# A change to a kernel

A Trainium2 kernel in Tile. Each change is traced through the code before it is run; then its result is given, and at the end why.

## The inputs

From the reference program:

~~~python
D_MODEL = 1024
BATCH = 1
SEQ = 256
DEPTH = 2
MEM_LEN = 256
CONV_CH = D_MODEL // 4
CONV_WIDTH = 31
CONV_PAD = (CONV_WIDTH - 1) // 2
DIFF_HEADS = 4
DIFF_W = D_MODEL // 2
DIFF_DV = DIFF_W // DIFF_HEADS
DIFF_DH = DIFF_DV // 2
DIFF_QK_W = DIFF_HEADS * 2 * DIFF_DH
MEM_HEADS = 4
MEM_W = D_MODEL // 4
MEM_DH = MEM_W // MEM_HEADS
MIX_W = CONV_CH + DIFF_W + MEM_W
IN_W = 2 * CONV_CH + 2 * DIFF_QK_W + DIFF_W + MEM_W
D_FF = 4 * D_MODEL
N_BUCKETS = 32
MAX_DISTANCE = 128
Q_BLOCK = 128
ALPHA = (2.0 * DEPTH) ** 0.25
BETA = (8.0 * DEPTH) ** -0.25
LN_EPS = 1e-5
DEPTH_2 = 1
CHUNK = 64
EPS = 1e-6
ATTN_HEADS = 16
HEAD_DIM = 64
Q_RANK = 256
KV_RANK = 128
IDX_HEADS = 16
IDX_DIM = 64
TOPK_MAX = 256
NUM_BUCKETS = 32
D_INNER = 2 * D_MODEL
SSD_HEADDIM = 64
SSD_HEADS = D_INNER // SSD_HEADDIM
SSD_GROUPS = 8
D_STATE = 128
CONV_W = 4
CONV_DIM = D_INNER + 2 * SSD_GROUPS * D_STATE
D_FF_2 = -(-8 * D_MODEL // (3 * 256)) * 256
IN_COLS = int(sum(IN_SIZES))
def setup_inputs(seed=0):
    out = dict(first_inputs(seed))
    for name, value in second_inputs(seed + 1).items():
        if name != "x":
            out[name + "_2"] = value
    return out
def setup_inputs(seed=0):
    import zlib
    import numpy as np
    out = dict(_drawn_inputs(seed))
    spreads = {}
    factors = {'conv_b': 7.12,
     'conv_ln_g': 8.0,
     'conv_ln_b': 8.0,
     'lambda_q1': 3.715,
     'lambda_k1': 3.048,
     'lambda_q2': 4.105,
     'lambda_k2': 4.213,
     'diff_norm_g': 8.0,
     'post_norm_mix_2': 3.797,
     'pre_norm_ffn_2': 2.833,
     'post_norm_ffn_2': 4.113,
     'q_norm_2': 5.859,
     'kv_norm_2': 8.0,
     'rel_bias_2': 4.253,
     'kidx_norm_2': 6.589,
     'conv_b_2': 8.0,
     'd_skip_2': 3.568,
     'ssd_norm_2': 4.002}
    for name, (base, spread) in spreads.items():
        noise = np.random.default_rng([zlib.crc32(name.encode()), seed]).standard_normal(out[name].shape)
        drawn = base * np.exp(spread * noise) if base else spread * noise
        out[name] = __import__('jax').numpy.asarray(drawn.astype(out[name].dtype))
    for name, factor in factors.items():
        out[name] = (out[name] * factor).astype(out[name].dtype)
    return out
~~~

## The kernel

This version passes the check below. Parts that the changes do not touch are left out, as marked.

~~~python
import math
from contextlib import ExitStack
import numpy as np
import concourse.bass as bass
import concourse.tile as tile
from concourse import mybir
from concourse.masks import make_identity
from concourse._compat import with_exitstack
import concourse._compat as _compat
def _quiet(msg, *args, **kwargs):
    pass
_compat.warn_once_per_call_stack = _quiet
_compat.log.warn_once_per_call_stack = _quiet
try:
    import concourse.bass as _b
    _b.log.warn_once_per_call_stack = _quiet
except Exception:
    pass
F32 = mybir.dt.float32
F32R = mybir.dt.float32r
BF16 = mybir.dt.bfloat16
I32 = mybir.dt.int32
AF = mybir.ActivationFunctionType
OP = mybir.AluOpType
AX = mybir.AxisListType
D = 1024
S = 256
NT = S // 128
KD = D // 128
DEPTH = 2
ALPHA = (2.0 * DEPTH) ** 0.25
LN_EPS = 1e-5
IN_W = 2304
D_FF = 4096
IN_COLS = 8688
RAW, SPLIT, CUT = 2, 4, 1024
STARTS = [0, 1, 2, 3, 4, 5, 6, 7, 8, 12, 16, 23, 32, 46, 64, 91]
def bucket_of(rel):
    n = abs(rel)
    return max(i for i in range(16) if n >= STARTS[i]) + (16 if rel > 0 else 0)
# ... lines 41 to 45 left out
    step = np.zeros((32, 4, 32), np.float32)
# ... lines 47 to 53 left out
    shp = np.zeros((128, 448), np.float32)
# ... lines 55 to 63 left out
    def cols(w, c0, n=256, k=8, k0=0):
        return w[128 * k0:128 * (k0 + k), c0:c0 + n].reshape(k, 128, n).transpose(1, 0, 2)
    def rows(w, i):
        return w[256 * i:256 * i + 256].reshape(2, 128, -1).transpose(1, 0, 2)
# ... lines 68 to 114 left out
COLS = [[("b_in", 36), ("conv_b", 4), ("diff_norm_g", 2), ("conv_b_2", 32), ("ssd_norm_2", 16), ("c_2", 8), ("q_norm_2", 2),
# ... lines 116 to 119 left out
COL_AT = {}
# ... lines 121 to 125 left out
ROWS = ["lambda_q1", "lambda_k1", "lambda_q2", "lambda_k2", "dt_bias_2", "a_log_2", "d_skip_2"]
# ... lines 127 to 129 left out
    wts = np.zeros((len(units), 128, 2048), np.float32)
# ... lines 131 to 146 left out
def unit_shapes():
    u = weight_units(lambda n, l: np.broadcast_to(np.float32(0), SHAPES[n]))
    return {k: (i, v.shape) for i, (k, v) in enumerate(u.items())}
SHAPES = {"w_mem_kv": (D, 512), "w_in": (D, IN_W), "w_out": (D, D), "w_up": (D, D_FF), "w_down": (D_FF, D),
          "w_in_2": (D, IN_COLS), "w_qidx_2": (256, 1024), "w_uq_2": (256, 2048), "w_uv_2": (16, 128, 64),
          "w_o_attn_2": (D, D), "w_o_ssd_2": (2048, D), "w_out_2": (D, D), "w_ffn_in_2": (D, 5632), "w_ffn_out_2": (2816, D)}
UNITS = unit_shapes()
def dram(ap, offset, dims):
    return bass.AP(tensor=ap.tensor, offset=ap.offset + offset, ap=dims)
class Kernel:
    def __init__(self, ctx, tc, a, out, dump=None):
        self.ctx, self.tc, self.nc, self.a, self.out = ctx, tc, tc.nc, a, out
        self.dump = dump or (lambda name, ap: None)
        self.pools = {}
        pool = self.pool(ctx)
        self.cst = pool("cst", 1)
        self.wts = pool("wts", 4)
        self.xp = pool("xp", 2)
        self.sm = pool("sm", 6)
        self.ps = pool("ps", 2, space=bass.MemoryType.PSUM)
        self.scr = pool("scr", 1, space=bass.MemoryType.DRAM)
    def pool(self, ctx):
        return lambda name, bufs, **kw: ctx.enter_context(self.tc.tile_pool(name=name, bufs=bufs, **kw))
    def ring(self, pool, **bufs):
        for tag, n in bufs.items():
            self.pools[tag] = (pool, n)
    def new(self, tag, shape, dt=F32):
        pool, n = self.pools[tag]
        return pool.tile(list(shape), dt, tag=tag, name=tag, bufs=n)
    def pair(self, tag, shape):
        return [self.new(tag, shape, F32R) for _ in range(2)]
    def small(self, n, dt=F32):
        return self.sm.tile([128, n], dt, tag=f"sm{n}", name=f"sm{n}", bufs=4 if n > 32 else 6)
    def acc(self, shape=(128, 512)):
        return self.ps.tile(list(shape), F32, tag="acc", name="acc", bufs=4)
    def mm(self, shape=(128, 2, 256)):
        return self.ps.tile(list(shape), F32, tag="mm", name="mm", bufs=2)
    def tr(self, shape=(128, 4, 128)):
        return self.ps.tile(list(shape), F32, tag="tr", name="tr", bufs=2)
    def weight(self, *key, lo_on=None, cut=CUT, parts=1):
# ... lines 187 to 190 left out
        raw = self.wts.tile([128, n], F32, tag="raw", name="raw", bufs=RAW)
# ... lines 192 to 194 left out
        hi = self.wts.tile(shape, F32R, tag="hi", name="hi", bufs=SPLIT)
        lo = self.wts.tile(shape, F32R, tag="lo", name="lo", bufs=SPLIT)
# ... lines 197 to 202 left out
    def mm3(self, out, l, r, start, stop):
        t = self.nc.tensor
        t.matmul(out=out, lhsT=l[0], rhs=r[0], start=start, stop=False)
        t.matmul(out=out, lhsT=l[0], rhs=r[1], start=False, stop=False)
        t.matmul(out=out, lhsT=l[1], rhs=r[0], start=False, stop=stop)
    def ws_unit(self, w, xT, p):
        nk = w[0].shape[1]
        for c in range(w[0].shape[-1] // 128):
            for k in range(nk):
                self.mm3(p[:, c, :], [q[:, k, 128 * c:128 * c + 128] for q in w], [q[:, k, :] for q in xT], k == 0, k == nk - 1)
    def tok_unit(self, w, xT, p, t):
        nk = w[0].shape[1]
        for k in range(nk):
            self.mm3(p, [q[:, k, 128 * t:128 * t + 128] for q in xT], [q[:, k, :] for q in w], k == 0, k == nk - 1)
    def tok_halves(self, ws, xT, p, t):
        for h in range(2):
            for k in range(4):
                self.mm3(p, [q[:, 4 * h + k, 128 * t:128 * t + 128] for q in xT], [q[:, k, :] for q in ws[h]],
                         h == 0 and k == 0, h == 1 and k == 3)
    def down(self, acc, xT, ks, w, t, first, last):
        for j, k in enumerate(ks):
            for c in range(2):
                self.mm3(acc[c], [q[:, k, 128 * t:128 * t + 128] for q in xT], [q[:, j, 512 * c:512 * c + 512] for q in w],
                         first and j == 0, last and j == len(ks) - 1)
    def rsqrt(self, v, n):
        vec = self.nc.vector
        y, t, u = self.small(n), self.small(n), self.small(n)
        self.nc.gpsimd.tensor_tensor(out=y, in0=v, in1=self.mhalf[:, 0:n], op=OP.pow)
        vec.tensor_tensor(out=t, in0=y, in1=y, op=OP.mult)
        vec.scalar_tensor_tensor(out=t, in0=t, scalar=-0.5, in1=v, op0=OP.mult, op1=OP.mult)
        vec.scalar_tensor_tensor(out=u, in0=t, scalar=1.5, in1=y, op0=OP.add, op1=OP.mult)
        return u
    def rms(self, ss, n, scale, eps):
        v = self.small(n)
        self.nc.vector.tensor_scalar(out=v, in0=ss, scalar1=scale, scalar2=eps, op0=OP.mult, op1=OP.add)
        return self.rsqrt(v, n)
    def ln_stats(self, parts, eps):
        vec = self.nc.vector
        st = self.small(6 * len(parts))
        for i, x in enumerate(parts):
            vec.bn_stats(out=st[:, 6 * i:6 * i + 6], in_=x)
        mv = self.small(2)
        vec.bn_aggr(out=mv, in_=st.rearrange("p (n s) -> p n s", n=len(parts)))
        v = self.small(1)
        vec.tensor_scalar(out=v, in0=mv[:, 1:2], scalar1=eps, scalar2=None, op0=OP.add)
        return mv, self.rsqrt(v, 1)
    def transposes(self, x, n):
        p = self.tr((128, n, 128))
        for i in range(n):
            self.nc.tensor.transpose(out=p[:, i, :], in_=x[:, i * 128:i * 128 + 128], identity=self.ident)
        return p
    def split(self, hi, lo, src):
        self.nc.scalar.activation(hi, src, AF.Copy)
        self.nc.vector.tensor_tensor(out=lo, in0=src, in1=hi.bitcast(F32), op=OP.subtract)
    def split_t(self, x, pair, k, t):
        p = self.transposes(x, 4)
        s = (slice(None), slice(k, k + 4), slice(128 * t, 128 * t + 128))
        self.split(pair[0][s], pair[1][s], p)
    def layer_norm(self, z, g, b, xT, t):
        vec = self.nc.vector
        h = [slice(0, 512), slice(512, 1024)]
        mv, r = self.ln_stats([z[:, s] for s in h], LN_EPS)
        for s in h:
            vec.scalar_tensor_tensor(out=z[:, s], in0=z[:, s], scalar=mv[:, 0:1], in1=g[:, s], op0=OP.subtract, op1=OP.mult)
        for i, s in enumerate(h):
            vec.scalar_tensor_tensor(out=z[:, s], in0=z[:, s], scalar=r, in1=b[:, s], op0=OP.mult, op1=OP.add)
            if xT is not None:
                self.split_t(z[:, s], xT, 4 * i, t)
    def row(self, ap, offset, n=D, eng=None):
        t = self.new("row", [128, n])
        (eng or self.nc.sync).dma_start(out=t, in_=dram(ap, offset, [[0, 128], [1, n]]))
        return t
    def col(self, name, i=0):
        tile_, n = COL_AT[name]
        return self.cols[:, tile_, n + i:n + i + 1]
    def constants(self):
        nc, vec, a, cst = self.nc, self.nc.vector, self.a, self.cst
        self.ident = cst.tile([128, 128], F32, name="ident")
        make_identity(nc, self.ident)
        self.mhalf = cst.tile([128, 8], F32, name="mhalf")
        nc.gpsimd.memset(self.mhalf, -0.5)
        self.shp = cst.tile([128, 448], F32, name="shp")
        self.cols = cst.tile([128, 4, 128], F32, name="cols")
    def columns(self):
        nc, vec, a, cst = self.nc, self.nc.vector, self.a, self.cst
        rows = self.new("t2", [128, 4, 128])
        nc.gpsimd.dma_start(out=rows, in_=a["cols"])
        p = self.transposes(rows.rearrange("p a b -> p (a b)"), 4)
        vec.tensor_copy(self.cols, p)
        self.scaled = cst.tile([128, 36], F32, name="scaled")
        vec.tensor_scalar(out=self.scaled, in0=self.cols[:, 0, 0:36], scalar1=0.125, scalar2=None, op0=OP.mult)
        self.dg = cst.tile([128, 2], F32, name="dg")
        brow = cst.tile([128, 96], F32, name="brow")
        nc.gpsimd.dma_start(out=brow, in_=dram(a["rows"], 512, [[0, 128], [1, 96]]))
        lam = self.new("t2", [128, 512])
        nc.gpsimd.dma_start(out=lam, in_=dram(a["rows"], 0, [[0, 128], [1, 512]]))
        nc.gpsimd.dma_start(out=self.shp, in_=a["shp"])
        self.dtb, self.al, self.dskip = brow[:, 0:32], brow[:, 32:64], brow[:, 64:96]
        pr = lam.rearrange("p (i j l d) -> p i j l d", i=2, j=2, l=2)
        e = self.small(4)
        vec.tensor_tensor(out=pr[:, :, 0], in0=pr[:, :, 0], in1=pr[:, :, 1], op=OP.mult)
        for i in range(2):
            vec.tensor_reduce(out=e[:, 2 * i:2 * i + 2], in_=pr[:, i, 0], axis=AX.X, op=OP.add)
        nc.scalar.activation(e, e, AF.Exp)
        self.nlam = cst.tile([128, 2], F32, name="nlam")
        vec.tensor_tensor(out=self.nlam, in0=e[:, 2:4], in1=e[:, 0:2], op=OP.subtract)
        for l in range(DEPTH):
            lam_init = 0.8 - 0.6 * math.exp(-0.3 * l)
            vec.tensor_scalar(out=self.nlam[:, l:l + 1], in0=self.nlam[:, l:l + 1], scalar1=-lam_init, scalar2=None, op0=OP.add)
            vec.tensor_scalar(out=self.dg[:, l:l + 1], in0=self.col("diff_norm_g", l), scalar1=1.0 - lam_init, scalar2=None, op0=OP.mult)
    def toeplitz(self):
        nc, a = self.nc, self.a
        hot = self.new("t2", [32, 512])
        nc.gpsimd.dma_start(out=hot, in_=a["hot"][:, 0:512])
        rb = self.cst.tile([32, 4], F32, name="rb")
        nc.gpsimd.dma_start(out=rb, in_=a["rel_bias"])
        p = self.mm((128, 512))
        nc.tensor.matmul(out=p[0:4, :], lhsT=rb, rhs=hot, start=True, stop=True)
        e = self.new("t2", [4, 512])
        nc.scalar.activation(e, p[0:4, :], AF.Copy)
        d = self.scr.tile([4, 512], F32, name="off")
        nc.gpsimd.dma_start(out=d, in_=e)
        rep = self.scr.tile([128, 2048], F32, name="off_rep")
        nc.gpsimd.dma_start(out=rep, in_=dram(d, 0, [[0, 128], [1, 2048]]))
        self.toep = self.b1.tile([128, 4, 384], F32, name="toep")
        nc.gpsimd.dma_start(out=self.toep, in_=dram(rep, 127, [[2047, 128], [512, 4], [1, 384]]))
    def load(self):
        nc, a = self.nc, self.a
        self.memT = self.pair("mh", [128, KD, S])
        ms = []
        for t in range(NT):
            m = self.new("s", [128, D])
            for h in range(2):
                nc.sync.dma_start(out=m[:, 512 * h:512 * h + 512], in_=a["mem"][0, t * 128:t * 128 + 128, 512 * h:512 * h + 512])
                self.split_t(m[:, 512 * h:512 * h + 512], self.memT, 4 * h, t)
            if t == 0:
                wv = self.weight("mem", 0, 1, parts=2)
        wk = self.weight("mem", 0, 0)
        self.x = []
        for t in range(NT):
            x = self.xp.tile([128, D], F32, name="x", tag="x")
            nc.sync.dma_start(out=x, in_=a["x"][0, t * 128:t * 128 + 128, :])
            self.x.append(x)
        g, b = self.row(a["emb_ln_g"], 0), self.row(a["emb_ln_b"], 0)
        self.xT = self.pair("xT", [128, KD, S])
        for t in range(NT):
            self.layer_norm(self.x[t], g, b, self.xT, t)
        self.kmT = self.b1.tile([128, 2, 2, S], F32, name="kmT")
        self.vm = self.b1.tile([128, 2, 2, 256], F32, name="vm")
        self.mem_kv(0, wk, wv)
        self.mem_kv(1, *[self.weight("mem", 1, i) for i in range(2)])
    def mem_kv(self, l, wk, wv):
        nc = self.nc
        p = self.mm()
        for t in range(NT):
            self.tok_unit(wv, self.memT, p[:, t, :], t)
        nc.scalar.activation(self.vm[:, l], p, AF.Copy)
        p = self.mm()
        self.ws_unit(wk, self.memT, p)
        nc.scalar.activation(self.kmT[:, l], p, AF.Copy)
    def conv_in(self, l):
        nc, vec, act = self.nc, self.nc.vector, self.nc.scalar
        bias = self.new("t2", [128, 512])
        nc.gpsimd.dma_start(out=bias, in_=dram(self.a["lay"], 1536 * l + 1024, [[0, 128], [1, 512]]))
        self.u = u = self.b1.tile([128, 2, 286], F32, name="u")
# ... lines 368 to 379 left out
    def chan(self, l, nm, c0, dst, bias, scale, **kw):
        for h in range(dst.shape[1] // 2):
            p = self.mm()
            self.ws_unit(self.weight(nm, l, h, **kw), self.xT, p)
            for c in range(2):
                self.nc.scalar.activation(dst[:, 2 * h + c, :], p[:, c, :], AF.Identity, bias=bias(18 * l + c0 + 2 * h + c), scale=scale)
    def values(self, l):
        nc, vec = self.nc, self.nc.vector
        ws = [self.weight("v", l, h, lo_on=nc.gpsimd) for h in range(2)]
        for t in range(NT):
            p = self.mm((128, 512))
            self.tok_halves(ws, self.xT, p, t)
            vec.tensor_tensor(out=self.v[t], in0=p, in1=self.cln[:, 512:1024], op=OP.add)
    def conv(self, l):
        vec, u = self.nc.vector, self.u
        self.cy = self.b1.tile([128, 2, 256], F32, name="cy")
        for c in range(2):
            y = self.cy[:, c, :]
            tap = lambda j: self.col("conv_w", 62 * l + 2 * j + c)
            vec.tensor_scalar(out=y, in0=u[:, c, 0:256], scalar1=tap(0), scalar2=self.col("conv_b", 2 * l + c), op0=OP.mult, op1=OP.add)
            for j in range(1, 31):
                vec.scalar_tensor_tensor(out=y, in0=u[:, c, j:j + 256], scalar=tap(j), in1=y, op0=OP.mult, op1=OP.add)
    def softmax_parts(self, s, mx, n):
        nm, sums = self.small(n), self.small(n)
        self.nc.vector.tensor_scalar(out=nm, in0=mx, scalar1=-1.0, scalar2=None, op0=OP.mult)
        for i in range(n):
            self.nc.scalar.activation(s[:, i, :], s[:, i, :], AF.Exp, bias=nm[:, i:i + 1], scale=1.0, accum_out=sums[:, i:i + 1])
        return sums
    def diff_scores(self, l, t, hp):
        nc, vec, act, pe = self.nc, self.nc.vector, self.nc.scalar, self.nc.tensor
# ... lines 410 to 427 left out
        vec.reciprocal(out=r, in_=sums)
        vec.tensor_scalar(out=c2, in0=r, scalar1=self.nlam[:, l:l + 1], scalar2=None, op0=OP.mult)
        return s, r, c2
    def diff_values(self, l, t, hp, s, r, c2):
        nc, vec, act, pe = self.nc, self.nc.vector, self.nc.scalar, self.nc.tensor
# ... lines 433 to 435 left out
        at = self.new("t2", [128, 2, 256])
# ... lines 437 to 455 left out
        vec.tensor_tensor(out=o, in0=po, in1=r[:, :, None].to_broadcast([128, 4, 128]), op=OP.mult)
        p = self.transposes(o.rearrange("p a b -> p (a b)"), 4)
        hi, lo = (q[:, 2:6, 128 * t:128 * t + 128] for q in self.mixT)
        act.activation(hi, p, AF.Identity, scale=self.dg[:, l:l + 1])
        vec.scalar_tensor_tensor(out=lo, in0=p, scalar=self.dg[:, l:l + 1], in1=hi.bitcast(F32), op0=OP.mult, op1=OP.subtract)
    def mem_attention(self, l, t):
        nc, vec, act, pe = self.nc, self.nc.vector, self.nc.scalar, self.nc.tensor
# ... lines 463 to 471 left out
        vec.tensor_scalar(out=nm, in0=mx, scalar1=-1.0, scalar2=None, op0=OP.mult)
# ... lines 473 to 476 left out
        vec.reciprocal(out=r, in_=sums)
# ... lines 478 to 489 left out
        vec.tensor_tensor(out=o.rearrange("p (i f) d -> p i f d", f=2), in0=po.rearrange("p (i f) d -> p i f d", f=2),
                          in1=rv[:, :, :, None].to_broadcast([128, 2, 2, 64]), op=OP.mult)
# ... lines 492 to 494 left out
    def conv_out(self, l, t):
        nc, vec, act, cln = self.nc, self.nc.vector, self.nc.scalar, self.cln
# ... lines 497 to 502 left out
        vec.scalar_tensor_tensor(out=z, in0=pf, scalar=mv[:, 0:1], in1=cln[:, 0:256], op0=OP.subtract, op1=OP.mult)
        vec.scalar_tensor_tensor(out=z, in0=z, scalar=r, in1=cln[:, 256:512], op0=OP.mult, op1=OP.add)
        act.activation(th, z, AF.Tanh, scale=0.5)
        vec.scalar_tensor_tensor(out=z, in0=th, scalar=1.0, in1=z, op0=OP.add, op1=OP.mult)
        p2 = self.transposes(z, 2)
        s = (slice(None), slice(0, 2), slice(128 * t, 128 * t + 128))
        hi, lo = self.mixT[0][s], self.mixT[1][s]
        act.activation(hi, p2, AF.Copy, scale=0.5)
        vec.scalar_tensor_tensor(out=lo, in0=p2, scalar=0.5, in1=hi.bitcast(F32), op0=OP.mult, op1=OP.subtract)
    def close(self, t, acc, alpha, g, b, xT):
        vec, z = self.nc.vector, self.x[t]
        for c in range(2):
            s = slice(512 * c, 512 * c + 512)
            if alpha is None:
                vec.tensor_tensor(out=z[:, s], in0=acc[c], in1=z[:, s], op=OP.add)
            else:
                vec.scalar_tensor_tensor(out=z[:, s], in0=z[:, s], scalar=alpha, in1=acc[c], op0=OP.mult, op1=OP.add)
        self.layer_norm(z, g, b, xT, t)
    def mixer_ops(self, l):
        nc, vec, gp, a = self.nc, self.nc.vector, self.nc.gpsimd, self.a
        self.cln = self.row(a["lay"], 1536 * l)
        self.v = [self.b1.tile([128, 512], F32, name="v", tag=f"v{t}") for t in range(NT)]
        self.kT = self.new("kq", [128, 4, S])
        self.qT = self.new("kq", [128, 4, S])
        self.qmT = self.b1.tile([128, 2, S], F32, name="qmT")
        self.conv_in(l)
        eighth = lambda c: self.scaled[:, c:c + 1]
        self.chan(l, "k", 8, self.kT, lambda c: self.col("b_in", c), 1.0)
        self.chan(l, "q", 4, self.qT, eighth, 0.125)
        self.mixT = self.pair("mh", [128, KD, S])
        d = [(0, 0), (0, 1), (1, 0), (1, 1)]
        st = self.diff_scores(l, 0, 0)
        self.values(l)
        for n, (t, hp) in enumerate(d):
            if n < 3:
                nxt = self.diff_scores(l, *d[n + 1])
            self.diff_values(l, t, hp, *st)
            st = nxt
            if n == 0:
                self.chan(l, "qm", 16, self.qmT, eighth, 0.125, lo_on=gp)
            if n % 2:
                self.mem_attention(l, t)
            for m in range(2):
                self.position_bias_part(8 * l + 2 * n + m)
        bo = self.row(a["b_out"], D * l)
        for t in range(NT):
            gp.tensor_scalar(out=self.x[t], in0=self.x[t], scalar1=ALPHA, scalar2=None, op0=OP.mult)
            gp.tensor_tensor(out=self.x[t], in0=self.x[t], in1=bo, op=OP.add)
        order = (1, 2, 3, 0)
        ws = [self.weight("out", l, i, lo_on=gp) for i in order[:2]]
        self.conv(l)
        ws += [self.weight("out", l, i) for i in order[2:]]
# ... lines 555 to 557 left out
    def layer(self, l):
        nc, vec, act, a = self.nc, self.nc.vector, self.nc.scalar, self.a
        order, ws = self.mixer_ops(l)
        g, b = self.row(a["ln1_g"], D * l), self.row(a["ln1_b"], D * l)
        xT = self.pair("xT", [128, KD, S])
        for t in range(NT):
            acc = [self.acc(), self.acc()]
            for n, i in enumerate(order):
                self.down(acc, self.mixT, (2 * i, 2 * i + 1), ws[n], t, n == 0, n == 3)
            self.close(t, acc, None, g, b, xT)
        self.dump(f"x1_{l}", self.x[0])
        def relu2(p, shape):
            r = self.new("t2", shape)
            act.activation(r, p, AF.Relu)
            vec.tensor_tensor(out=r, in0=r, in1=p, op=OP.mult)
            return r
        def up(j):
            h = self.new("mh", [128, 2, 4, S], F32R)
            ws = [self.weight("up", l, 2 * j + u) for u in range(2)]
            if j == 0:
                for t in range(NT):
                    p = self.mm((128, 512))
                    for u in range(2):
                        self.tok_unit(ws[u], xT, p[:, 256 * u:256 * u + 256], t)
                    self.split_t(relu2(p, [128, 512]), (h[:, 0], h[:, 1]), 0, t)
            else:
                for u in range(2):
                    p = self.mm()
                    self.ws_unit(ws[u], xT, p)
                    self.split(h[:, 0, 2 * u:2 * u + 2, :], h[:, 1, 2 * u:2 * u + 2, :], relu2(p, [128, 2, 256]))
            return h[:, 0], h[:, 1]
        acc = [[self.acc(), self.acc()] for _ in range(NT)]
        hs = [up(0)]
        for j in range(6):
# ... lines 592 to 595 left out
            for i in range(2):
                w = self.weight("down", l, 2 * j + i)
                for t in range(NT):
                    self.down(acc[t], hs[j], (2 * i, 2 * i + 1), w, t, j == 0 and i == 0, False)
        hs.append(up(7))
        g, b = self.row(a["ln2_g"], D * l), self.row(a["ln2_b"], D * l)
        self.xT = self.pair("xT", [128, KD, S]) if l + 1 < DEPTH else None
        ws = [self.weight("down", l, 12 + i) for i in range(4)]
        for t in range(NT):
            for i in range(4):
                self.down(acc[t], hs[6 + i // 2], (2 * (i % 2), 2 * (i % 2) + 1), ws[i], t, False, i == 3)
            self.close(t, acc[t], ALPHA, g, b, self.xT)
        self.dump(f"x2_{l}", self.x[0])
    def modulation_part(self, n):
        nc, vec, a = self.nc, self.nc.vector, self.a
        if n == 0:
            i, c0 = COL_AT["c_2"]
            cc = self.cols[:, i, c0:c0 + 8]
            self.sc = self.cst.tile([128, 8], F32, name="silu_c")
# ... lines 615 to 617 left out
            self.modr = self.cst.tile([128, 192], F32, name="modr")
        acc = self.new("t2", [128, 512])
        for h in range(4):
            w = self.new("s", [128, 2, 512])
            nc.sync.dma_start(out=w, in_=a["ada"][n, h])
            for k in range(2):
                s = self.sc[:, 2 * h + k:2 * h + k + 1]
                if h == 0 and k == 0:
                    vec.tensor_scalar(out=acc, in0=w[:, k, :], scalar1=s, scalar2=None, op0=OP.mult)
                else:
                    vec.scalar_tensor_tensor(out=acc, in0=w[:, k, :], scalar=s, in1=acc, op0=OP.mult, op1=OP.add)
        t = self.new("t2", [128, 512])
        vec.transpose(out=t, in_=acc)
        vec.tensor_reduce(out=self.modr[:, 16 * n:16 * n + 16], in_=t.rearrange("p (c i) -> p c i", i=32), axis=AX.X, op=OP.add)
    def modulation_end(self):
        nc, vec = self.nc, self.nc.vector
        place = self.new("t2", [128, 4, 128])
        nc.gpsimd.dma_start(out=place, in_=self.a["place"])
        p = self.tr((128, 48))
        r = self.modr.rearrange("p (c q) -> p c q", q=4)
        for q in range(4):
            nc.tensor.matmul(out=p, lhsT=place[:, q, :], rhs=r[:, :, q], start=q == 0, stop=q == 3)
        m = self.modc = self.cst.tile([128, 48], F32, name="modc")
        i, n = COL_AT["ada_b_2"]
        vec.tensor_tensor(out=m, in0=p, in1=self.cols[:, i, n:n + 48], op=OP.add)
        for c, nm, one in ((8, "pre_norm_mix_2", 1.0), (16, "post_norm_mix_2", 0.0), (32, "pre_norm_ffn_2", 1.0), (40, "post_norm_ffn_2", 0.0)):
            n = COL_AT[nm][1]
            vec.scalar_tensor_tensor(out=m[:, c:c + 8], in0=m[:, c:c + 8], scalar=one, in1=self.cols[:, i, n:n + 8], op0=OP.add, op1=OP.mult)
        p = self.tr((128, 128))
        nc.tensor.transpose(out=p[0:48, :], in_=m, identity=self.ident)
        g = self.new("t1", [48, 128])
        vec.tensor_copy(g, p[0:48, :])
        self.gates = self.scr.tile([16, 128], F32, name="gates")
        nc.gpsimd.dma_start(out=self.gates[0:8, :], in_=g[16:24, :])
        nc.gpsimd.dma_start(out=self.gates[8:16, :], in_=g[40:48, :])
    def position_bias(self):
        nc, vec, gp, a = self.nc, self.nc.vector, self.nc.gpsimd, self.a
        pos = a["positions_2"]
        one = lambda dt=F32: self.new("t1", [128, 256], dt)
        pr = one(I32)
        nc.gpsimd.dma_start(out=pr, in_=dram(pos, 0, [[0, 128], [1, 256]]))
        pc = self.b1.tile([128, 2], I32, name="pos_col")
        nc.gpsimd.dma_start(out=pc, in_=dram(pos, 0, [[1, 128], [128, 2]]))
        pe = self.b1.tile([128, 2], I32, name="pos_end")
        vec.tensor_scalar(out=pe, in0=pc, scalar1=63, scalar2=None, op0=OP.bitwise_or)
        def parts(src, mk):
            r = []
            for op, k in ((OP.arith_shift_right, 12), (OP.bitwise_and, 4095)):
                d, i = mk(F32), mk(I32)
                vec.tensor_scalar(out=i, in0=src, scalar1=k, scalar2=None, op0=op)
                vec.tensor_copy(d, i)
                r.append(d)
            return r
        rh, rl = parts(pr, one)
        ch, cl = parts(pc, lambda dt: self.small(2, dt))
        eh, el = parts(pe, lambda dt: self.small(2, dt))
        self.nadm = self.cst.tile([128, 2, 256], F32, name="nadm")
        self.reld = self.scr.tile([256, 256], BF16, name="reld")
        for t in range(NT):
            d, relb = one(), one(BF16)
            s = slice(t, t + 1)
            vec.tensor_scalar(out=d, in0=rh, scalar1=ch[:, s], scalar2=4096.0, op0=OP.subtract, op1=OP.mult)
            vec.scalar_tensor_tensor(out=d, in0=rl, scalar=cl[:, s], in1=d, op0=OP.subtract, op1=OP.add)
            vec.tensor_scalar(out=relb, in0=d, scalar1=128.0, scalar2=-128.0, op0=OP.min, op1=OP.max)
            nc.gpsimd.dma_start(out=self.reld[128 * t:128 * t + 128, :], in_=relb)
            vec.tensor_scalar(out=d, in0=rh, scalar1=eh[:, s], scalar2=4096.0, op0=OP.subtract, op1=OP.mult)
            vec.scalar_tensor_tensor(out=d, in0=rl, scalar=el[:, s], in1=d, op0=OP.subtract, op1=OP.add)
            vec.tensor_scalar(out=self.nadm[:, t, :], in0=d, scalar1=0.0, scalar2=-3.0e38, op0=OP.is_gt, op1=OP.mult)
        hs = self.new("t1", [32, 128])
        nc.gpsimd.dma_start(out=hs, in_=a["hot"][:, 512:640])
        rb = self.new("t1", [32, 16])
        nc.gpsimd.dma_start(out=rb, in_=a["rel_bias_2"])
        p = self.tr()
        nc.tensor.matmul(out=p[:, 0, 0:16], lhsT=hs, rhs=rb, start=True, stop=True)
        bd = self.new("t1", [128, 2, 64])
        for i in range(4):
            vec.tensor_scalar(out=bd[:, 0, 16 * i:16 * i + 16], in0=p[:, 0, 0:16], scalar1=self.shp[:, 384 + i:385 + i], scalar2=None, op0=OP.mult)
        vec.memset(bd[:, 1], 0.0)
        self.bd = [[self.b1.tile([128, 128], F32R, name=f"bd{g}{i}") for i in range(2)] for g in range(2)]
        for g in range(2):
            for i in range(2):
                s = slice(64 * i, 64 * i + 64)
                vec.tensor_copy(self.bd[g][0][:, s], bd[:, i ^ g, :])
                vec.tensor_tensor(out=self.bd[g][1][:, s], in0=bd[:, i ^ g, :], in1=self.bd[g][0][:, s].bitcast(F32), op=OP.subtract)
        self.bias = self.scr.tile([256, 4096], F32, name="bias2")
    def position_bias_part(self, m):
        nc, gp = self.nc, self.nc.gpsimd
        rel = self.new("rel", [128, 4, 256], BF16)
        for x in range(4):
            nc.sync.dma_start(out=rel[:, x, :], in_=dram(self.reld, 4096 * m + 1024 * x, [[256, 4], [0, 32], [1, 256]]))
        p = self.tr((128, 2, 256))
        for x in range(2):
            for g in range(2):
                st = self.new("step", [128, 256], F32R)
                gp.tensor_scalar(out=st, in0=rel[:, 2 * x + g, :], scalar1=self.shp[:, 388:389], scalar2=None, op0=OP.is_ge)
                for i in range(2):
                    nc.tensor.matmul(out=p[:, x, :], lhsT=self.bd[g][i], rhs=st, start=g == 0 and i == 0, stop=g == 1 and i == 1)
        o = self.new("t2", [128, 2, 256])
        nc.scalar.activation(o, p, AF.Copy)
        nc.sync.dma_start(out=dram(self.bias, 65536 * m, [[256, 128], [32768, 2], [1, 256]]), in_=o)
    def modulated(self, t, shift, gain, hT):
        nc, vec, act = self.nc, self.nc.vector, self.nc.scalar
        xn = self.new("s", [128, D])
        ss = self.small(1)
        act.activation(xn, self.x[t], AF.Square, accum_out=ss)
        r = self.rms(ss, 1, 1.0 / D, 1e-6)
        for h in range(2):
            hs = slice(512 * h, 512 * h + 512)
            vec.tensor_scalar(out=xn[:, hs], in0=self.x[t][:, hs], scalar1=r, scalar2=None, op0=OP.mult)
            p = self.transposes(xn[:, hs], 4)
            y = self.new("t2", [128, 4, 128])
            for k in range(4):
                kk = 4 * h + k
                vec.tensor_scalar(out=y[:, k, :], in0=p[:, k, :], scalar1=self.modc[:, gain + kk:gain + kk + 1],
                                  scalar2=self.modc[:, shift + kk:shift + kk + 1], op0=OP.mult, op1=OP.add)
            s = (slice(None), slice(4 * h, 4 * h + 4), slice(128 * t, 128 * t + 128))
            self.split(hT[0][s], hT[1][s], y)
    def first_part(self):
        nc, vec, act, gp, a = self.nc, self.nc.vector, self.nc.scalar, self.nc.gpsimd, self.a
        b2 = self.b2
        ws = [self.weight("first", h) for h in range(2)]
        self.widx = b2.tile([128, 2, 16], F32, name="widx")
        dt = b2.tile([128, 2, 32], F32, name="dt")
        self.qnT = [b2.tile([128, 2, S], F32R, name=f"qnT{i}") for i in range(2)]
        self.kvT = b2.tile([128, S], F32, name="kvT")
        self.kvTs = [b2.tile([128, S], F32R, name=f"kvTs{i}") for i in range(2)]
        self.kiT = b2.tile([128, S], F32, name="kiT")
        self.dt = dt
        return ws
    def first_matmuls(self, ws, t):
        p = self.acc((128, 496))
        self.tok_halves(ws, self.hT, p, t)
        return p
    def first_rest(self, t, p):
        nc, vec, act, dt = self.nc, self.nc.vector, self.nc.scalar, self.dt
        ss = self.small(3)
        junk = self.new("t1", [128, 256])
        for i, (c, n) in enumerate(((0, 256), (256, 128), (384, 64))):
            act.activation(junk[:, :n], p[:, c:c + n], AF.Square, scale=n ** -0.5, accum_out=ss[:, i:i + 1])
        r = self.rms(ss, 3, 1.0, 1e-6)
        z = self.new("t2", [128, 512])
        for i, (c, n) in enumerate(((0, 256), (256, 128), (384, 64))):
            vec.tensor_scalar(out=z[:, c:c + n], in0=p[:, c:c + n], scalar1=r[:, i:i + 1], scalar2=None, op0=OP.mult)
# ... lines 761 to 768 left out
        vec.tensor_scalar(out=self.kiT[:, s], in0=pt[:, 3, :], scalar1=self.col("kidx_norm_2"), scalar2=None, op0=OP.mult)
        vec.tensor_scalar(out=self.kvT[:, s], in0=pt[:, 2, :], scalar1=self.col("kv_norm_2"), scalar2=None, op0=OP.mult)
        self.split(self.kvTs[0][:, s], self.kvTs[1][:, s], self.kvT[:, s])
        vec.tensor_scalar(out=self.widx[:, t, :], in0=p[:, 448:464], scalar1=1.0 / 32, scalar2=None, op0=OP.mult)
        vec.tensor_tensor(out=dt[:, t, :], in0=p[:, 464:496], in1=self.dtb, op=OP.add)
    def steps(self):
        nc, vec, act, b2, dt = self.nc, self.nc.vector, self.nc.scalar, self.b2, self.dt
        v = dt.rearrange("p t h -> p (t h)")
        e, s1, s2, q = (self.small(64) for _ in range(4))
        act.activation(e, v, AF.Abs)
        act.activation(e, e, AF.Exp, scale=-1.0)
        vec.tensor_scalar(out=s1, in0=e, scalar1=2.0, scalar2=None, op0=OP.add)
        vec.reciprocal(out=s1, in_=s1)
        vec.tensor_tensor(out=s1, in0=s1, in1=e, op=OP.mult)
        vec.tensor_tensor(out=s2, in0=s1, in1=s1, op=OP.mult)
        vec.tensor_scalar(out=q, in0=s2, scalar1=2.0 / 17, scalar2=2.0 / 15, op0=OP.mult, op1=OP.add)
# ... lines 785 to 787 left out
        vec.tensor_tensor(out=q, in0=q, in1=s1, op=OP.mult)
        vec.scalar_tensor_tensor(out=v, in0=v, scalar=0.0, in1=q, op0=OP.max, op1=OP.add)
        act.activation(self.al, self.al, AF.Exp)
        dA = b2.tile([128, 2, 32], F32, name="dA")
        vec.scalar_tensor_tensor(out=dA, in0=dt, scalar=-1.0, in1=self.al[:, None, :].to_broadcast([128, 2, 32]), op0=OP.mult, op1=OP.mult)
        tri, ones = self.shp[:, 0:128], self.shp[:, 128:256]
        p = self.tr((128, 512))
        nc.tensor.matmul(out=p[:, 0:64], lhsT=tri, rhs=dA.rearrange("p t h -> p (t h)"), start=True, stop=True)
        nc.tensor.matmul(out=p[:, 64:96], lhsT=ones, rhs=dA[:, 0, :], start=True, stop=True)
        self.cum = b2.tile([128, 3, 32], F32, name="cum")
        vec.tensor_copy(self.cum[:, 0:2, :].rearrange("p t h -> p (t h)"), p[:, 0:64])
        vec.tensor_tensor(out=self.cum[:, 2, :], in0=self.cum[:, 0, :], in1=p[:, 64:96], op=OP.subtract)
        p = self.tr((128, 512))
        for t in range(NT):
            nc.tensor.matmul(out=p[0:32, 128 * t:128 * t + 128], lhsT=dA[:, t, :], rhs=tri, start=True, stop=True)
        cr = self.new("t1", [32, 256])
        vec.tensor_copy(cr, p[0:32, 0:256])
        self.cumd = self.scr.tile([32, 256], F32, name="cumd")
        nc.gpsimd.dma_start(out=self.cumd, in_=cr)
    def index_scores(self):
        nc, vec, act, pe = self.nc, self.nc.vector, self.nc.scalar, self.nc.tensor
        w = self.weight("qidx", 0)
        qiT = [self.new("q4", [128, 4, S]) for _ in range(2)]
# ... lines 811 to 817 left out
        self.mask = self.b2.tile([128, 2, 256], F32, name="mask")
        for t in range(NT):
            isc = self.mask[:, t, :]
            for hp in range(4):
# ... lines 822 to 827 left out
                for f in range(2):
                    rl = self.new("t2", [128, 2, 256])
                    act.activation(rl, pa[f], AF.Relu)
                    for i in range(2):
                        h = 4 * hp + 2 * i + f
                        vec.scalar_tensor_tensor(out=isc, in0=rl[:, i, :], scalar=self.widx[:, t, h:h + 1], op0=OP.mult, op1=OP.add,
                                                 in1=self.nadm[:, t, :] if hp + f + i == 0 else isc)
    def select(self, t):
        vec, isc = self.nc.vector, self.mask[:, t, :]
        for n in range(8):
            m8 = self.small(8)
            vec.max(out=m8, in_=isc)
            vec.match_replace(out=isc, in_to_replace=m8, in_values=isc, imm_value=-3.4e38)
        vec.tensor_scalar(out=isc, in0=isc, scalar1=-3.3e38, scalar2=-3.0e38, op0=OP.is_ge, op1=OP.mult)
        vec.tensor_tensor(out=isc, in0=isc, in1=self.nadm[:, t, :], op=OP.min)
    def queries(self):
# ... lines 844 to 866 left out
    def gate_unit(self, nm, i, g, part=None, **kw):
        if part != 1:
            w = self.weight(nm, i, **kw)
            p = self.mm()
            self.tok_unit(w, self.hT, p[:, 0, :], 0)
            if part == 0:
                return w, p
        else:
            w, p = kw["state"]
        self.tok_unit(w, self.hT, p[:, 1, :], 1)
        self.nc.scalar.activation(g[:, :, 256 * i:256 * i + 256], p, AF.Tanh, scale=0.5)
    def attention(self, t, hc):
        nc, vec, act, pe, gp = self.nc, self.nc.vector, self.nc.scalar, self.nc.tensor, self.nc.gpsimd
        bias = self.new("bias", [128, 4, 256])
        nc.sync.dma_start(out=bias, in_=dram(self.bias, 128 * t * 4096 + 1024 * hc, [[4096, 128], [256, 4], [1, 256]]))
        gp.tensor_tensor(out=bias, in0=bias, in1=self.mask[:, t, None, :].to_broadcast([128, 4, 256]), op=OP.add)
# ... lines 883 to 894 left out
        vec.reciprocal(out=r, in_=sums)
        py = self.mm((128, 4, 64))
# ... lines 897 to 907 left out
        vec.tensor_tensor(out=y, in0=py, in1=r[:, :, None].to_broadcast([128, 4, 64]), op=OP.mult)
# ... lines 909 to 911 left out
    def attention_out(self):
        vec = self.nc.vector
        ws = [self.weight("oattn", i) for i in range(4)]
        for t in range(NT):
            acc = [self.acc(), self.acc()]
            for i in range(4):
                self.down(acc, self.yT, (2 * i, 2 * i + 1), ws[i], t, i == 0, i == 3)
            for c in range(2):
                s = self.ga[:, t, 512 * c:512 * c + 512]
                vec.scalar_tensor_tensor(out=s, in0=s, scalar=1.0, in1=acc[c], op0=OP.add, op1=OP.mult)
    def conv4(self, p, tiles, out):
        vec, act, hw = self.nc.vector, self.nc.scalar, self.hw
        for i, c in enumerate(tiles):
            act.activation(out[:, i, :], p[:, i, :], AF.Identity, scale=hw[:, 96 + c:97 + c], bias=hw[:, 128 + c:129 + c])
            for j in (2, 1, 0):
                n = 3 - j
                vec.scalar_tensor_tensor(out=out[:, i, n:], in0=p[:, i, :256 - n], scalar=hw[:, 32 * j + c:32 * j + c + 1],
                                         in1=out[:, i, n:], op0=OP.mult, op1=OP.add)
        th = self.new("th", [128, 2, 256])
        act.activation(th, out, AF.Tanh)
        vec.scalar_tensor_tensor(out=out, in0=th, scalar=1.0, in1=out, op0=OP.add, op1=OP.mult)
    def scan_in(self, g):
        vec, act = self.nc.vector, self.nc.scalar
# ... lines 935 to 946 left out
        vec.scalar_tensor_tensor(out=zs, in0=zs, scalar=1.0, in1=p, op0=OP.add, op1=OP.mult)
        return bc, xs, zs
    def scan_group(self, g, bc, xs, zs):
        nc, vec, act, pe, gp = self.nc, self.nc.vector, self.nc.scalar, self.nc.tensor, self.nc.gpsimd
# ... lines 951 to 963 left out
        vec.tensor_tensor(out=cbm, in0=p[:, 0:384], in1=self.shp[:, 0:384], op=OP.mult)
        vec.tensor_tensor(out=m, in0=m, in1=cbm[:, None, :].to_broadcast([128, 4, 384]), op=OP.mult)
# ... lines 966 to 972 left out
        gp.tensor_tensor(out=xd, in0=xh, in1=self.dt[:, :, s4, None].to_broadcast([128, 2, 4, 64]), op=OP.mult)
# ... lines 974 to 997 left out
    def scan(self):
# ... lines 999 to 1002 left out
        for g in range(8):
# ... lines 1004 to 1006 left out
            if g:
                w = self.weight("ossd", g - 1, lo_on=gp)
                for t in range(NT):
                    self.down(acc[t], yT[g - 1], (0, 1), w, t, g == 1, False)
# ... lines 1011 to 1024 left out
    def residual(self, t, acc, g, out=False):
        nc, vec, act = self.nc, self.nc.vector, self.nc.scalar
        ss = self.small(2)
        junk = self.new("t2", [128, 512])
        for c in range(2):
            act.activation(junk, acc[c], AF.Square, accum_out=ss[:, c:c + 1])
# ... lines 1031 to 1042 left out
    def mixer(self, pool):
        nc, vec, gp, cst = self.nc, self.nc.vector, self.nc.gpsimd, self.cst
        self.hT = self.pair("hT", [128, KD, S])
        self.ssq = self.b2.tile([128, 2, 8], F32, name="ssq")
        self.hw = self.b2.tile([128, 160], F32, name="hw")
# ... lines 1048 to 1051 left out
        with ExitStack() as c2:
            p2 = self.pool(c2)("b2a", 1)
            self.ring(p2, q4=4, kvw=2, bias=2, s=2, act=2)
            self.modulated(0, 0, 8, self.hT)
            ws = self.first_part()
            pf = [self.first_matmuls(ws, 0)]
            st = [self.gate_unit("gb", i, self.gb, part=0) for i in range(2)]
            self.modulated(1, 0, 8, self.hT)
            self.first_rest(0, pf[0])
            pf.append(self.first_matmuls(ws, 1))
            self.first_rest(1, pf[1])
            for i in range(2):
                self.gate_unit("gb", i, self.gb, part=1, state=st[i])
            self.yT = self.pair("act", [128, KD, S])
            self.index_scores()
# ... lines 1067 to 1072 left out
            for n in range(8):
                self.attention(n // 4, n % 4)
                if n < 5:
                    self.gate_unit(*units[n])
            gp.tensor_scalar(out=self.gb, in0=self.gb, scalar1=1.0, scalar2=None, op0=OP.add)
            self.attention_out()
        self.dump("ya", self.ga)
        with ExitStack() as c2:
            p2 = self.pool(c2)("b2s", 1)
            self.ring(p2, bc=2, xs=2, zs=2, th=2, cr=2, m=2, cbm=1, xh=1, xd=1, y=1, yT=4, u=1)
            return self.scan()
    def second_block(self):
        nc, vec, act, a = self.nc, self.nc.vector, self.nc.scalar, self.a
        with ExitStack() as c1:
            self.b2 = self.pool(c1)("b2", 1)
            self.ring(self.b2, hT=2, g=2, t2=3, t1=2)
            mT = self.mixer(c1)
            self.dump("mT", mT[0])
            hT, g = self.mix_out(c1, mT)
        self.dump("x3", self.x[0])
    def mix_out(self, c1, mT):
        nc, vec, act, a = self.nc, self.nc.vector, self.nc.scalar, self.a
        b3 = self.pool(c1)("b3", 1)
        self.ring(b3, h2=2, t2=4, hf=6, row=1, s=2)
        g = self.row(self.gates, 0)
        hT = self.pair("h2", [128, KD, S])
        ws = [self.weight("out2", i) for i in range(4)]
        for t in range(NT):
# ... lines 1101 to 1104 left out
            self.modulated(t, 24, 32, hT)
        g = self.row(self.gates, D)
        def glu(pg, pu, shape):
            u = self.new("t2", shape)
            act.activation(u, pg, AF.Tanh, scale=0.5)
            vec.scalar_tensor_tensor(out=u, in0=u, scalar=1.0, in1=pg, op0=OP.add, op1=OP.mult)
            vec.tensor_tensor(out=u, in0=u, in1=pu, op=OP.mult)
            return u
        def up(j):
            wg, wu = self.weight("gate", j), self.weight("up2", j)
            h = self.pair("hf", [128, 2, S])
            if j == 0:
                for t in range(NT):
                    p = self.mm()
                    self.tok_unit(wg, hT, p[:, 0, :], t)
                    self.tok_unit(wu, hT, p[:, 1, :], t)
                    u = glu(p[:, 0, :], p[:, 1, :], [128, 256])
                    pt = self.transposes(u, 2)
                    s = (slice(None), slice(None), slice(128 * t, 128 * t + 128))
                    self.split(h[0][s], h[1][s], pt)
            else:
                pg, pu = self.mm(), self.mm()
                self.ws_unit(wg, hT, pg)
                self.ws_unit(wu, hT, pu)
                self.split(h[0], h[1], glu(pg, pu, [128, 2, 256]))
            return h
        acc = [[self.acc(), self.acc()] for _ in range(NT)]
        hs = [up(0)]
        for j in range(9):
            hs.append(up(j + 1))
            w = self.weight("down2", j)
            for t in range(NT):
                self.down(acc[t], hs[j], (0, 1), w, t, j == 0, False)
        hs.append(up(10))
        ws = [self.weight("down2", j) for j in (9, 10)]
        for t in range(NT):
            for i in range(2):
                self.down(acc[t], hs[9 + i], (0, 1), ws[i], t, False, i == 1)
            self.residual(t, acc[t], g, out=True)
        return hT, g
    def run(self, stop=None):
        nc, tc = self.nc, self.tc
        self.constants()
        with ExitStack() as c1:
            self.b1 = self.pool(c1)("b1", 1)
            self.ring(self.b1, mh=3, xT=2, row=2, kq=2, s=2, t2=4, t1=4, step=4, rel=1)
            self.load()
            self.columns()
            self.toeplitz()
            self.position_bias()
            for l in range(DEPTH):
                self.layer(l)
                if stop == f"layer{l}":
                    break
        if stop is None:
            self.second_block()
        else:
            for t in range(NT):
                nc.sync.dma_start(out=self.out[0, 128 * t:128 * t + 128, :], in_=self.x[t])
@with_exitstack
def tile_kernel(ctx: ExitStack, tc: tile.TileContext, a, out, dump=None, stop=None):
    Kernel(ctx, tc, a, out, dump).run(stop)
def kernel(**inputs):
    import concourse.bacc as _bacc
    import concourse.tile as _tile
    from concourse import mybir as _mybir
    from concourse.bass_utils import run_bass_kernel_spmd as _run
    nc = _bacc.Bacc("TRN2", target_bir_lowering=False, num_devices=1)
    arrays, args = {}, {}
    for name, value in pack(inputs).items():
        v = np.ascontiguousarray(value)
        arrays[f"in_{name}"] = v
        args[name] = nc.dram_tensor(f"in_{name}", v.shape, _mybir.dt.from_np(v.dtype), kind="ExternalInput").ap()
    out = nc.dram_tensor("out_0", (1, S, D), F32, kind="ExternalOutput").ap()
    with _tile.TileContext(nc) as tc:
        tile_kernel(tc, args, out)
    r = _run(nc, [arrays], core_ids=[0])
    return r.results[0]["out_0"]
~~~

## The check

Each version is built for the chip and then run in the instruction-level simulator with its race detector on. The run must end, and the outputs must be finite and agree with the reference within bounds. A version can fail by a data race, a semaphore race, a deadlock, NaN or inf, wrong values, a read of memory that it has not written, or a refusal by the build. The simulator fills memory that was never written with NaN and refuses most reads of bytes that still belong to an earlier tile. Tile gives a tile its slot at its first write; tiles of one tag take their slots in the order in which the code first writes them, while other ready work may be reordered; a deadlock over slots is found when the kernel is built. The race detector takes semaphore waits and drains, with what follows from them, as order. Queue order serves between TensorE's matmuls and transposes, except in the row-tile case below; on another engine it does not order a compute instruction's write after an earlier compute instruction's read, whatever the distance. It also counts as data races, when nothing orders them, two engines on one PSUM bank and 32-partition quadrant, reads included; two matmuls from different row tiles of one tiling mode into one bank and quadrant; and two Pool instructions in which different Q7 cores both read or both write the same 16 partitions, the cores being counted from each operand's start partition. A wait on an engine's compute instruction covers its earlier compute instructions. Most reads of SBUF or PSUM bytes last written under another tensor's name are refused, padding included.

## Change 1, to the kernel above

~~~diff
--- before.py
+++ after.py
@@ -668,7 +668,9 @@
                 vec.tensor_copy(d, i)
                 r.append(d)
             return r
-        rh, rl = parts(pr, one)
+        held = self.new("step", [128, 4, 256])
+        hold = iter((held[:, 0, :], one(I32), held[:, 1, :], one(I32)))
+        rh, rl = parts(pr, lambda dt: next(hold))
         ch, cl = parts(pc, lambda dt: self.small(2, dt))
         eh, el = parts(pe, lambda dt: self.small(2, dt))
         self.nadm = self.cst.tile([128, 2, 256], F32, name="nadm")
@@ -701,18 +703,18 @@
                 vec.tensor_tensor(out=self.bd[g][1][:, s], in0=bd[:, i ^ g, :], in1=self.bd[g][0][:, s].bitcast(F32), op=OP.subtract)
         self.bias = self.scr.tile([256, 4096], F32, name="bias2")
     def position_bias_part(self, m):
-        nc, gp = self.nc, self.nc.gpsimd
+        nc, vec = self.nc, self.nc.vector
         rel = self.new("rel", [128, 4, 256], BF16)
         for x in range(4):
             nc.sync.dma_start(out=rel[:, x, :], in_=dram(self.reld, 4096 * m + 1024 * x, [[256, 4], [0, 32], [1, 256]]))
+        st = self.new("step", [128, 4, 256], F32R)
+        vec.tensor_scalar(out=st, in0=rel, scalar1=self.shp[:, 388:389], scalar2=None, op0=OP.is_ge)
         p = self.tr((128, 2, 256))
         for x in range(2):
             for g in range(2):
-                st = self.new("step", [128, 256], F32R)
-                gp.tensor_scalar(out=st, in0=rel[:, 2 * x + g, :], scalar1=self.shp[:, 388:389], scalar2=None, op0=OP.is_ge)
                 for i in range(2):
-                    nc.tensor.matmul(out=p[:, x, :], lhsT=self.bd[g][i], rhs=st, start=g == 0 and i == 0, stop=g == 1 and i == 1)
-        o = self.new("t2", [128, 2, 256])
+                    nc.tensor.matmul(out=p[:, x, :], lhsT=self.bd[g][i], rhs=st[:, 2 * x + g, :], start=g == 0 and i == 0, stop=g == 1 and i == 1)
+        o = self.new("bo", [128, 2, 256])
         nc.scalar.activation(o, p, AF.Copy)
         nc.sync.dma_start(out=dram(self.bias, 65536 * m, [[256, 128], [32768, 2], [1, 256]]), in_=o)
     def modulated(self, t, shift, gain, hT):
@@ -1147,7 +1149,7 @@
         self.constants()
         with ExitStack() as c1:
             self.b1 = self.pool(c1)("b1", 1)
-            self.ring(self.b1, mh=3, xT=2, row=2, kq=2, s=2, t2=4, t1=4, step=4, rel=1)
+            self.ring(self.b1, mh=3, xT=2, row=2, kq=2, s=2, t2=4, t1=3, step=1, rel=1, bo=1)
             self.load()
             self.columns()
             self.toeplitz()
~~~

### Trace

1. Hunks in order.
   - `position_bias`: `rh` and `rl` become slices 0 and 1 of a new tile `held` (tag `step`, [128, 4, 256] F32). The two I32 scratch tiles stay in `t1`. An iterator `hold` supplies all four.
   - `position_bias_part`: `gp` becomes `vec`. Four `gp.tensor_scalar` calls into four [128, 256] `step` tiles become one `vec.tensor_scalar` into one [128, 4, 256] F32R tile. The matmul rhs becomes `st[:, 2 * x + g, :]`.
   - The output tile `o` moves from tag `t2` to a new tag `bo`.
   - `ring`: `t1` 4→3, `step` 4→1, `bo=1` is new.

2. Does the iterator hand out the right objects? `parts` runs `d, i = mk(F32), mk(I32)`, so trip 1 takes `held[:, 0, :]` as d and the first I32 tile as i. Trip 2 takes `held[:, 1, :]` and the second I32 tile. That is four calls for four items, with no StopIteration. The dtypes agree: `tensor_scalar` with a shift or an and writes I32 from I32 `pr`, and `tensor_copy(d, i)` converts to F32. The later `parts(pc, ...)` and `parts(pe, ...)` use `self.small`, unchanged.

3. Are unwritten bytes of `held` read? Slices 2 and 3 are never written. The only readers are `in0=rh` and `in0=rl` in the t loop, which touch slices 0 and 1, both written by `tensor_copy` first.

4. `t1` with 3 slots in `position_bias`, by first write: pr slot 0, i1 slot 1, i2 slot 2. pr's last reader is the write of i2, so d(t=0) takes a freed slot: i1's or pr's. relb(0) takes another.
   - At t=0, d and relb are live together with at most i2, which is dead after its copy.
   - At t=1, d takes the third slot. relb(1) needs a slot from d(0), dead after `self.nadm[:, 0, :]` is written, or from relb(0), dead after its DMA to `reld`.
   - Then hs and rb take slots as relb(0), d(1) and relb(1) die. hs and rb are live together until the matmul, and bd is first written after that matmul.
   - The peak is two or three live tiles. In the old code rh and rl held two of four slots for the whole loop; they now sit in `step`. Each new slot depends only on code printed earlier, so no cycle forms here.

5. Other users of `t1` under the b1 ring: `modulation_end` holds one tile, `g`. `conv_in`, `conv_out`, `mem_attention`, `diff_scores` and `diff_values` are partly left out. Whether one of them keeps four `t1` tiles at once is not shown. The second block rings `t1=2` on its own pool, so it is unaffected.

6. `step` with one slot: first writes come in the order held, st(m=0), st(1), up to st(15).
   - held's last reader is the second `scalar_tensor_tensor` with `in0=rl` at t=1 (the one using `el`), in `position_bias`, which `run` calls before any `layer`.
   - Trip m=0: st waits for held's release, then the eight matmuls read it.
   - Trip m=7, a middle one: st(7) waits for the matmuls of m=6. These need `tr` slots, which earlier readers free.
   - Trip m=15: the same.
   
   No st stays live past its own call, so no later-coded instruction is needed for a release. The old code needed four tiles per call, so four slots gave one call's worth as well.

7. The new vector instruction: out F32R [128, 4, 256] in SBUF, in0 BF16 of the same shape, and a pointer scalar `self.shp[:, 388:389]` in F32. All start at partition 0. The Trainium skill's VectorE page says a pointer scalar is read at its own dtype and the compute is fp32, so the comparison is that of the GpSimd form, and 0 and 1 are exact in F32R. The other vector instructions' operands start at partition 0 too, so the two-quadrant hang needs no further test. The producer dtype is F32R, as for `bd`.

8. Is `rel` fully written before the single read? The four DMAs fill `rel[:, 0..3, :]` under one tile, and st reads all four. Tile puts st behind each DMA. `rel` has one slot, so the next call's DMAs wait for st. The source `reld` is written whole by both t trips.

9. Indices into st: the (x, g) pairs (0,0), (0,1), (1,0), (1,1) give 0, 1, 2, 3. The old `rel[:, 2 * x + g, :]` fed the same pairs. Each rhs is [128, 256]. The output `p[:, x, :]` is 1 KiB of a 2 KiB bank. The x=1 start clears the bank's written bits, but the x=0 group has already ended and its data stay. Values are unchanged.

10. `bo` with one slot: `activation(o, p, AF.Copy)` writes all of it, then a sync DMA reads it. The next call's copy waits for that DMA, which depends only on o. The destination at m=15 ends at 983040+32768+32767=1048575, the last element of 256×4096. All sixteen calls come from `mixer_ops`, inside the b1 scope that has `bo`.

11. Space grows by 2048 − 1024 = 1 KiB; `step` is 4×1024 before and 1×4096 after. The sum in bytes per partition, with 32-byte padding:
   - cst 8064.
   - wts 81920, if `raw`, `hi` and `lo` are 8 KiB each.
   - xp 8192.
   - sm about 2560 from the sizes printed.
   - b1 rings: mh 24576, xT 16384, row 8192, kq 8192, s 8192, t2 8192, t1 3072, step 4096, rel 2048, bo 2048, in all 84992.
   - b1 singles: toep 6144, kmT 4096, vm 4096, u 2304, cy 2048, v 4096, qmT 2048, pos 64, bd 2048, in all 26944.
   
   The total is 212672. The Trainium skill's SBUF page gives about 208 KiB usable, about 212,800 bytes, so only some 150 bytes are left. A left-out small tag or b1 tile could use that up, but none is shown. The old total was 211648, so keeping `t1=4` would have given 213696, over the limit. The smaller `t1` is what makes `bo` fit.

12. Removed waits: the GpSimd→TensorE edges become VectorE→TensorE edges, which Tile generates from the same tile accesses. On VectorE, st's neighbours touch other tiles. Moving `o` off `t2` only lightens `t2`.

13. Weighing: no printed line shows a fault in order, values or slots. The main exposure is the SBUF total, only some 150 bytes under the limit on the visible sum, and then a hidden holder of four `t1` tiles. The riskiest new access is st reusing held's only slot; it is closed by held's last reader in `position_bias`, coded before every `position_bias_part`. The version should be expected to pass, with a build refusal for space as the likeliest alternative.

Verdict before the run: it passes the check (chance of passing: 77 in 100).

### Result

The version passed the check.

## Why change 1 passed

A near version deadlocked:

~~~text
DeadlockException: Deadlock detected!
Tile u_3571 (needed by I-3572, InstMemset from kernel.py::368) is waiting for a slot of tag 'u' (without tag= or offset=, a tile's tag is its name) of pool 'b1' (bufs=1); all of that tag's slots are held by u_554.
Tile t1_503 (needed by I-506, InstTensorScalarPtr from kernel.py::681) is waiting for a slot of tag 't1' (without tag= or offset=, a tile's tag is its name) of pool 'b1' (bufs=3); all of that tag's slots are held by t1_476, t1_480, t1_502.
[cut]
~~~

From that version to this one:

~~~diff
--- before.py
+++ after.py
@@ -669,5 +669,7 @@
                 r.append(d)
             return r
-        rh, rl = parts(pr, one)
+        held = self.new("step", [128, 4, 256])
+        hold = iter((held[:, 0, :], one(I32), held[:, 1, :], one(I32)))
+        rh, rl = parts(pr, lambda dt: next(hold))
         ch, cl = parts(pc, lambda dt: self.small(2, dt))
         eh, el = parts(pe, lambda dt: self.small(2, dt))
~~~

The tightest place is the t loop of `position_bias` under `t1=3`. The rule comes from the message: a tile waits while all slots of its tag are held.

The near version kept `rh, rl = parts(pr, one)`, so both operands lived in `t1`. In a trip, `d` is also live when `relb` is first written. `rh`, `rl` and `d` are all read after that write, by the pair using `eh` and `el` and by the `self.nadm` line. That makes four tiles for three slots. The message shows it: `t1_503`, needed by I-506, waits while `t1_476`, `t1_480` and `t1_502` hold every slot. These are likely `relb`, `rh`, `rl` and `d`, and I-506 likely the min/max `tensor_scalar`. The `u_3571` wait on `u_554` is likely a knock-on of that stall; its pair is not explained by printed lines.

`held = self.new("step", [128, 4, 256])` moves the two long-lived operands out. In `t1`, `pr` and both I32 scratch tiles die before the loop, leaving three slots for `d` and `relb`.

`step` has one slot, but `held` is last read in the t=1 trip, and `run` calls `position_bias` before any `layer`, so the first `st` gets it. Only slices 0 and 1 of `held` are read, both written first. The earlier kernel was protected by `t1=4`.

On a chip. No chip run of this version is shown, and a pass in the simulator leaves that open.

The trace in hindsight. Step 4 decided it, naming that `rh` and `rl` would occupy two `t1` slots throughout the loop; step 6 closed the new cost, the single `step` slot. The recount holds: `t1` needs at most three at once, and the printed tiles sum to 212672 bytes against about 212,800. Step 5 rested on left-out lines and step 11 on unseen weight widths and small tags; the pass settles that no hidden holder of four `t1` tiles blocks the build and that the space fits. Step 13 ranked space as the likeliest failure, while the near version broke on slots.

To carry over. When a change lowers a tag's slot count, count the tiles of that tag that are still to be read when the next is first written, loop-long operands included; if some move to a tag with one slot, check that their last read can come before that tag's next first write.
